# A change to a kernel

A Trainium2 kernel in Tile for eight cores. Each change is traced through the code before it is run; then its result is given, and at the end why.

## The inputs

From the reference program:

~~~python
D_MODEL = 1024
BATCH = 1
SEQ = 256
DEPTH = 1
N_HEADS_ATTN = 8
HEAD_DIM = 64
ATTN_WIDTH = N_HEADS_ATTN * HEAD_DIM
MOBA_BLOCK = 256
MOBA_TOPK = 3
Q_CHUNK = 32
ROPE_THETA = 500000.0
ROT_DIM = HEAD_DIM // 4
CONV_WIDTH = 512
CONV_K = 3
N_BRANCH = 2
IN_COLS = 3 * ATTN_WIDTH + 3 * CONV_WIDTH + N_BRANCH * D_MODEL
N_GROUPS = 4
EXPERTS_PER_GROUP = 8
N_EXPERTS = N_GROUPS * EXPERTS_PER_GROUP
TOPK_IN_GROUP = 2
D_EXPERT = 512
MOE_BLOCK = 128
N_MOD = 6
EPS = 1e-6
kernel_name = "hybrid_moba_shortconv_hmoe_block"
_drawn_inputs = setup_float32
def setup_float32(seed: int = 0) -> dict:
    key = jax.random.key(0)
    ks = jax.random.split(key, 24)
    L, D = DEPTH, D_MODEL
    f32 = jnp.float32
    nrm = lambda k, shape, s: jax.random.normal(k, shape, f32) * s
    return {
        "x": nrm(ks[0], (BATCH, SEQ, D), 1.0),
        "c": nrm(ks[1], (BATCH, D), 1.0),
        "w_ada": nrm(ks[2], (L, D, N_MOD * D), 0.5 * D ** -0.5),
        "b_ada": nrm(ks[3], (L, N_MOD * D), 0.02),
        "g_norm1": 1.0 + nrm(ks[4], (L, D), 0.02),
        "g_norm2": 1.0 + nrm(ks[5], (L, D), 0.02),
        "w_in": nrm(ks[6], (L, D, IN_COLS), D ** -0.5),
        "g_q": 1.0 + nrm(ks[7], (L, HEAD_DIM), 0.02),
        "g_k": 1.0 + nrm(ks[8], (L, HEAD_DIM), 0.02),
        "conv_w": nrm(ks[9], (L, CONV_K, CONV_WIDTH), CONV_K ** -0.5),
        "conv_b": nrm(ks[10], (L, CONV_WIDTH), 0.02),
        "w_pa": nrm(ks[11], (L, ATTN_WIDTH, D), ATTN_WIDTH ** -0.5),
        "w_pb": nrm(ks[12], (L, CONV_WIDTH, D), CONV_WIDTH ** -0.5),
        "w_o": nrm(ks[13], (L, D, D), D ** -0.5),
        "w_rg": nrm(ks[14], (L, D, N_GROUPS), D ** -0.5),
        "b_rg": nrm(ks[15], (L, N_GROUPS), 0.01),
        "w_re": nrm(ks[16], (L, D, N_EXPERTS), D ** -0.5),
        "b_re": nrm(ks[17], (L, N_EXPERTS), 0.01),
        "w1": nrm(ks[18], (L, N_EXPERTS, D, D_EXPERT), D ** -0.5),
        "w3": nrm(ks[19], (L, N_EXPERTS, D, D_EXPERT), D ** -0.5),
        "w2": nrm(ks[20], (L, N_EXPERTS, D_EXPERT, D), D_EXPERT ** -0.5),
    }
def setup_float32(seed=0):
    import zlib
    import numpy as np
    out = dict(_drawn_inputs(seed))
    spreads = {}
    factors = {'g_norm1': 5.427,
     'g_norm2': 27.151,
     'g_q': 64.0,
     'g_k': 64.0,
     'conv_b': 54.474,
     'b_rg': 200.0,
     'b_re': 64.0}
    for name, (base, spread) in spreads.items():
        noise = np.random.default_rng([zlib.crc32(name.encode()), seed]).standard_normal(out[name].shape)
        drawn = base * np.exp(spread * noise) if base else spread * noise
        out[name] = __import__('jax').numpy.asarray(drawn.astype(out[name].dtype))
    for name, factor in factors.items():
        out[name] = (out[name] * factor).astype(out[name].dtype)
    return out
def setup_inputs():
    return {k: jnp.asarray(v).astype(jnp.bfloat16) for k, v in setup_float32(0).items()}
~~~

## The kernel

This version passes the check below. Parts that the changes do not touch are left out, as marked.

~~~python
import numpy as np
import concourse.bass as bass
import concourse.tile as tile
from concourse import mybir
ALL = ("core_a", "core_b", "hbm")
BF = mybir.dt.bfloat16
F16 = mybir.dt.float16
F32 = mybir.dt.float32
I32 = mybir.dt.int32
AF = mybir.ActivationFunctionType
ALU = mybir.AluOpType
AX = mybir.AxisListType
EPS = 1e-6
CAP = 32
PIECES = ((0, 512), (512, 256), (768, 256))
WIN = 6
ET = mybir.EngineType
ENGINES = (ET.Pool, ET.Activation, ET.PE, ET.DVE, ET.SP)
GROUPS = [list(range(8))]
def input_shard_spec():
    return {
        "w_ada": (None, None, ALL),
# ... lines 23 to 33 left out
    }
def _const_tables():
    p = np.arange(128)
    pos = np.arange(256, dtype=np.float32)
    inv = (np.float32(500000.0) ** (-np.arange(0, 16, 2, dtype=np.float32) / np.float32(16))).astype(np.float32)
    ang = pos[:, None] * inv[None, :]
    cos, sin = np.cos(ang).astype(np.float32), np.sin(ang).astype(np.float32)
    both = np.concatenate([a.reshape(2, 128, 8).transpose(1, 0, 2).reshape(128, 16) for a in (cos, sin)], axis=1)
    return np.ascontiguousarray(both.astype(np.float32))
def kernel(tc, ins, outs):
# ... lines 44 to 49 left out
    with (tc.sbuf_pool(name="sb", bufs=1) as sb, tc.psum_pool(name="ps", bufs=4) as ps,
          tc.psum_pool(name="ph", bufs=4) as ph):
        def T(shape, dt, name):
            return sb.tile(shape, dt, name=name)
        early = tc.sbuf_pool(name="early", bufs=1)
        early_p = early.__enter__()
        def TE(shape, dt, name):
            return early_p.tile(shape, dt, name=name)
        def P(shape, dt, name):
            return ps.tile(shape, dt, name=name, tag="bank")
        def PH(shape, dt, name):
            return ph.tile(shape, dt, name=name, tag="hold")
        class Ordered:
            def __init__(self, engine):
                self.engine = engine
            def __getattr__(self, name):
                f = getattr(self.engine, name)
                def call(*args, **kwargs):
                    i = f(*args, **kwargs)
                    self.last = tc.keep_in_program_order(i)
                    return i
                return call
        sp = Ordered(nc.sync)
        dma = sp.dma_start
        vec = Ordered(nc.vector)
# ... lines 75 to 77 left out
        mm = pe.matmul
        tr = pe.transpose
        def after(i, j):
            tc.add_manual_dep(i.ins, j.ins.name,
                              mybir.DependencyInfo(mybir.DependencyClass.Sync, mybir.DependencyReason.DATA),
                              reason="order of loads")
        def mask(m, bits):
            vec.tensor_scalar(m.bitcast(I32), m.bitcast(I32), bits, None, op0=ALU.bitwise_and)
        act.preload_act_table_set("natural_log_exp_and_others")
# ... lines 87 to 91 left out
        win = TE([128, 8, 640], BF, "win")
        win_v = ins["w_in"][0].rearrange("(k p) c -> p k c", p=128)
        grow = T([1, 128], BF, "grow")
        crow = T([4, 64], BF, "crow")
        con = T([128, table.shape[1]], F32, "con")
        wro = T([128, 36], BF, "wro")
        wr = T([128, 8, 36], BF, "wr")
        def load_win64(j):
            return dma(out=win[:, :, 64 * j:64 * j + 64], in_=win_v[:, :, bass.ds(pid * 64 + 512 * j, 64)])
        def load_wada(i):
            return dma(out=wada[:, 2 * i:2 * i + 2, :], in_=wada_v[:, 2 * i:2 * i + 2, :])
        dma(out=xt[:, 0, :], in_=ins["x"][0, 0:128, :])
        dma(out=rows[0:8, :], in_=ins["c"][0].rearrange("(k p) -> k p", p=128))
        dma(out=xt[:, 1, :], in_=ins["x"][0, 128:256, :])
        dma(out=rows[8:14, :], in_=ins["b_ada"][0].rearrange("(k p) -> k p", p=128))
        load_wada(0)
        dma(out=rowsg[0:8, :], in_=ins["g_norm1"][0].rearrange("(k p) -> k p", p=128))
        load_wada(1)
        dma(out=rowsg[8:16, :], in_=ins["g_norm2"][0].rearrange("(k p) -> k p", p=128))
        load_wada(2)
        load_wada(3)
        dma(out=grow[:, 0:64], in_=ins["g_q"][0:1, :])
        dma(out=grow[:, 64:128], in_=ins["g_k"][0:1, :])
        for j in (1, 0, 2, 3):
            load_win64(j)
        dma(out=wro[:, 0:4], in_=ins["w_rg"][0])
        dma(out=wro[:, 4:36], in_=ins["w_re"][0])
        dma(out=crow[0:3, :], in_=ins["conv_w"][0])
        dma(out=crow[3:4, :], in_=ins["conv_b"][0:1, :])
        identf = T([128, 128], F32, "identf")
        identb = T([128, 128], BF, "identb")
# ... lines 123 to 131 left out
        pool.memset(trib[:], 0.0)
        pool.affine_select(out=trib[:], in_=trib[:], compare_op=ALU.is_ge, fill=-1e30, base=0,
                           pattern=[[-1, 128]], channel_multiplier=1)
        UO = T([128, 256], BF, "UO")
        pool.memset(UO[:], 1.0)
        pool.affine_select(out=UO[:, 0:128], in_=UO[:, 0:128], compare_op=ALU.is_ge, fill=0.0, base=0,
                           pattern=[[1, 128]], channel_multiplier=-1)
        onesb = T([128, 128], BF, "onesb")
        pool.memset(onesb[:], 1.0)
        onesf = T([128, 32], F32, "onesf")
        pool.memset(onesf[:], 1.0)
        epsc = T([128, 1], F32, "epsc")
        pool.memset(epsc[:], EPS)
        X = T([32, 32, 32], BF, "X")
        pool.tensor_copy(X[:], identf[0:32, 0:32].unsqueeze(2).to_broadcast([32, 32, 32]))
        u = T([128, 258], F32, "u")
        pool.memset(u[0:64, 0:2], 0.0)
        Wc = T([128, 8, 256], BF, "Wc")
        st = T([128, 6], F32, "st")
        pool.memset(st[:], 0.0)
        kc = T([128, 6], F32, "kc")
        for i, v in enumerate((1.04 * 512, 1.04 * 256, 1.04, 4.16, 1.0, 1.0)):
            pool.memset(kc[:, i:i + 1], v)
        SM = T([6, 8], F32, "SM")
        mod_s = T([128, 6], F32, "mod_s")
        mod = T([128, 8, 6], F32, "mod")
        yab = T([64, 8, 256], F16, "yab")
        YAB = T([128, 8, 256], F16, "YAB")
        YA = YAB[0:64]
        PP = T([128, 4, 8, 128], F16, "PP")
        part = [PP[:, i] for i in range(2)]
        PR = [PP[:, 2 + i] for i in range(2)]
        FR = [T([128, 8, 128], F32, "FR%d" % i) for i in range(2)]
# ... lines 165 to 167 left out
        H2 = T([128, 2, 1024], BF, "H2")
        CW = T([128, 2, 36], F32, "CW")
        X1S = T([128, 2, 128], BF, "X1S")
        NP = range(len(PIECES))
        ys = [T([128, w], BF, "ys%d" % n) for n, (_, w) in enumerate(PIECES)]
        YR = [T([128, 8, w // 8], BF, "YR%d" % n) for n, (_, w) in enumerate(PIECES)]
        os_ = [T([128, 2, w // 8], BF, "os%d" % n) for n, (_, w) in enumerate(PIECES)]
        OA = [T([128, 2, 8, w // 8], BF, "OA%d" % n) for n, (_, w) in enumerate(PIECES)]
        L = slice(0, 64)
        with tc.collective(replica_groups=GROUPS,
                           shared_outs=[t[:] for t in (mod, wr, H2, CW, X1S, *FR, *YR, *OA)] + [YA, SM[:], *PR],
                           sems=16) as cc:
            s_mod, s_w, s_s, s_a, s_p0, s_p1, s_h, s_c, s_x, s_y0, s_y1, s_y2, s_o0, s_o1, s_o2, s_f = cc.sems
            bc = cc.remote_dma_broadcast_einops
            colp = P([128, 14], BF, "colp")
            tr(colp[:], rows[:], identb[0:14, 0:14])
            cols = T([128, 30], F32, "cols")
            vec.tensor_copy(cols[:, 0:14], colp[:])
            th = T([128, 8], F32, "th")
            act.activation(th[:], cols[:, 0:8], AF.Exp, scale=-1.0)
            vec.tensor_scalar(th[:], th[:], 1.0, None, op0=ALU.add)
            vec.reciprocal(th[:], th[:])
# ... lines 190 to 200 left out
            modp = P([128, 6], F32, "modp")
            def modp_mm(k):
                for i in range(6):
                    m = mm(modp[:, i:i + 1], lhsT=wada[:, k, 128 * i:128 * i + 128], rhs=sc[:, k:k + 1],
                           start=(k == 0 and i == 0), stop=(k == 7), skip_group_check=True)
                return m
            def x_tr(t):
                for k in range(8):
                    tr(tp[k // 4][:, k % 4, 128 * t:128 * t + 128], xn[:, t, 128 * k:128 * k + 128], identh[:])
# ... lines 210 to 219 left out
            vec.tensor_add(mod_s[:], modp[:], cols[:, 8:14])
            i1 = bc(mod[:], mod_s[:], remote_sem=s_mod, repeat="R p f -> S p R f")
            iw = bc(wr[:], wro[:], remote_sem=s_w, repeat="R p f -> S p R f")
            after(dma(out=con[:], in_=con_d[:]), gate)
            for j in (5, 4):
                load_win64(j)
            wp = T([64, 8, 256], BF, "wp")
            with tc.If(branch < 4) as cmp:
                nc.sync.dma_start(out=wp[:], in_=ins["w_pa"][0].rearrange("(r p) c -> p r c", p=64))
            with cmp.Else():
                nc.sync.dma_start(out=wp[:], in_=ins["w_pb"][0].rearrange("(r p) c -> p r c", p=64))
            wo = T([128, 2, 8, 128], BF, "wo")
            dma(out=wo[:], in_=ins["w_o"][0].rearrange("(b p) (k c) -> p b k c", p=128, c=128))
            last = [dma(out=win[:, 4 * i:4 * i + 4, 384:640],
                        in_=win_v[:, 4 * i:4 * i + 4, bass.ds(pid * 256 + 3072, 256)]) for i in range(2)]
            brow = T([1, 36], BF, "brow")
            dma(out=brow[:, 0:4], in_=ins["b_rg"][0:1, :])
            dma(out=brow[:, 4:36], in_=ins["b_re"][0:1, :])
            def wload(out_, in_):
                i = dma(out=out_, in_=in_)
                if len(last) >= WIN:
                    after(i, last[-WIN])
                last.append(i)
# ... lines 243 to 264 left out
            xoT = T([128, 8, 32], F32, "xoT")
            act.copy(xoT[:], xoT_p[:])
            colg = P([128, 16], BF, "colg")
            tr(colg[:], rowsg[:], identb[0:16, 0:16])
            vec.tensor_copy(cols[:, 14:30], colg[:])
            grp = P([128, 128], F32, "grp")
            mm(grp[:], lhsT=onesb[0:1, :], rhs=grow[:], start=True, stop=True)
            grb = T([128, 2, 64], F32, "grb")
            act.copy(grb[:], grp[:].rearrange("p (a d) -> p a d", a=2))
            cc.wait_inc(s_mod, i1, acquire=[mod[:]])
            modf = mod[:].rearrange("p r f -> p (r f)")
            A1 = T([128, 8], F32, "A1")
            vec.scalar_tensor_tensor(A1[:], modf[:, 8:16], 1.0, cols[:, 14:22], op0=ALU.add, op1=ALU.mult)
            hT = TE([128, 8, 256], F16, "hT")
            KO = (0, 4, 1, 5, 2, 6, 3, 7)
            for k in KO:
                if k >= 4:
                    act.activation(hT[:, k, :], tp[k // 4][:, k % 4, :], AF.Identity, scale=A1[:, k:k + 1], bias=modf[:, k:k + 1])
                else:
                    vec.tensor_scalar(hT[:, k, :], tp[k // 4][:, k % 4, :], A1[:, k:k + 1], modf[:, k:k + 1],
                                      op0=ALU.mult, op1=ALU.add)
            vec.tensor_reduce(st[:, 4:5], modf[:, 16:24], axis=AX.X, op=ALU.max, apply_absolute_value=True)
            pool.tensor_mul(st[:, 4:5], st[:, 4:5], st[:, 4:5])
            A2 = T([128, 8], F32, "A2")
            vec.scalar_tensor_tensor(A2[:], modf[:, 32:40], 1.0, cols[:, 22:30], op0=ALU.add, op1=ALU.mult)
            qkvp = P([128, 2, 192], F32, "qkvp")
            for k in KO:
                for t in range(2):
                    mm(qkvp[:, t, :], lhsT=hT[:, k, 128 * t:128 * t + 128], rhs=win[:, k, 0:192],
                       start=(k == 0 and t == 0), stop=(k == 7), skip_group_check=True)
            cvx = PH([128, 2, 256], F32, "cvx")
            cvb = PH([128, 256], F32, "cvb")
            for k in range(8):
                for (a_, j) in ((0, 0), (1, 2)):
                    mm(cvx[L, a_, :], lhsT=win[:, k, 192 + 64 * j:256 + 64 * j], rhs=hT[:, k, :],
                       start=(k == 0 and a_ == 0), stop=(k == 7), skip_group_check=True)
            for k in range(8):
                mm(cvb[L], lhsT=win[:, k, 256:320], rhs=hT[:, k, :], start=(k == 0), stop=(k == 7))
            ccp = P([128, 4], BF, "ccp")
            tr(ccp[L, :], crow[:], identb[0:4, 0:4])
            gram = P([128, 2, 128], F32, "gram")
            for c2 in range(2):
                for r in range(8):
                    w = wp[:, r, 128 * c2:128 * c2 + 128]
                    mm(gram[:, 0, :], lhsT=w, rhs=w, start=(c2 == 0 and r == 0), stop=(c2 == 1 and r == 7), skip_group_check=True)
            for c2 in range(2):
                for k in range(8):
                    mm(gram[:, 1, :], lhsT=wo[:, c2, k, :], rhs=wo[:, c2, k, :], start=False, stop=(c2 == 1 and k == 7), skip_group_check=True)
            qk_ps = qkvp[:, :, 0:128].rearrange("p t (a d) -> p t a d", a=2)
            sq = T([128, 2, 2, 64], F32, "sq")
            act.activation(sq[:], qk_ps, AF.Square)
            qg = T([128, 2, 2, 64], F32, "qg")
            vec.tensor_mul(qg[:], qk_ps, grb[:].unsqueeze(1).to_broadcast([128, 2, 2, 64]))
            qss = T([128, 4], F32, "qss")
            vec.tensor_reduce(qss[:], sq[:].rearrange("p t a d -> p (t a) d"), axis=AX.X, op=ALU.add)
            scratch = Wc[:].rearrange("p a b -> p (a b)")[:, 0:256]
            sqs = T([64, 4], F32, "sqs")
            act.activation(scratch[:, 0:128].rearrange("p (t d) -> p t d", t=2), qkvp[:, :, 128:192], AF.Square, accum_out=st[:, 2:3])
            act.activation(scratch[L], cvx[L, 0, :], AF.Square, accum_out=sqs[:, 0:1])
            rq = T([128, 2, 2], F32, "rq")
            rqf = rq[:].rearrange("p t a -> p (t a)")
            act.activation(rqf, qss[:], AF.Ln, scale=1.0 / 64, bias=epsc[:])
            act.activation(rqf, rqf, AF.Exp, scale=-0.5)
            q16 = qg[:].rearrange("p t a d -> p (t a) d")[:, :, 0:16].rearrange("p f (h d) -> p f h d", h=2)
            ra = T([128, 4, 2, 8], F32, "ra")
            rb = T([128, 4, 2, 8], F32, "rb")
            c4v = c4.rearrange("p (f d) -> p f d", f=4).unsqueeze(2).to_broadcast([128, 4, 2, 8])
            s4v = s4.rearrange("p (f d) -> p f d", f=4).unsqueeze(2).to_broadcast([128, 4, 2, 8])
            vec.tensor_mul(ra[:], q16, c4v)
# ... lines 334 to 336 left out
            kr = T([128, 2, 64], F32, "kr")
            vec.tensor_mul(kr[:], qg[:, :, 1, :], rq[:, :, 1:2].to_broadcast([128, 2, 64]))
            rq8 = T([128, 2], F32, "rq8")
            vec.tensor_scalar(rq8[:], rq[:, :, 0], 0.125, None, op0=ALU.mult)
            act.activation(scratch[L], cvx[L, 1, :], AF.Square, accum_out=sqs[:, 1:2])
            act.activation(scratch[L], cvb[L], AF.Square, accum_out=sqs[:, 2:3])
            cc4 = T([128, 4], F32, "cc4")
            vec.tensor_copy(cc4[L], ccp[L])
            vec.tensor_reduce(st[:, 0:2], gram[:], axis=AX.X, op=ALU.max)
            c24 = T([64, 4], F32, "c24")
            pool.tensor_mul(c24[:], cc4[L], cc4[L])
            pool.tensor_add(c24[:, 0:1], c24[:, 0:1], c24[:, 1:2])
            pool.tensor_add(c24[:, 0:1], c24[:, 0:1], c24[:, 2:3])
            pool.tensor_mul(sqs[:, 3:4], sqs[:, 0:1], sqs[:, 1:2])
            pool.tensor_mul(sqs[:, 3:4], sqs[:, 3:4], c24[:, 0:1])
            pool.tensor_add(sqs[:, 3:4], sqs[:, 3:4], c24[:, 3:4])
            pool.tensor_mul(st[L, 3:4], sqs[:, 3:4], sqs[:, 2:3])
            xbs = T([128, 256], F32, "xbs")
            act.copy(xbs[L], cvx[L, 0, :])
            qT_p = P([64, 256], F32, "qT_p")
            kT_p = P([64, 256], F32, "kT_p")
            for t in range(2):
                tr(qT_p[:, 128 * t:128 * t + 128], qg[:, t, 0, :], identf[:])
            for t in range(2):
                tr(kT_p[:, 128 * t:128 * t + 128], kr[:, t, :], identf[:])
            qT = T([64, 256], F32, "qT")
            kT = T([64, 256], F32, "kT")
            act.copy(qT[:], qT_p[:])
            vec.tensor_copy(kT[:], kT_p[:])
            stp = P([6, 128], F32, "stp")
            tr(stp[:], st[:], identf[:])
            smx = T([6, 1], F32, "smx")
            vec.tensor_reduce(smx[:], stp[:], axis=AX.X, op=ALU.max)
            ism = bc(SM[:], smx[:], remote_sem=s_s, repeat="R p f -> S p (R f)")
            scp = P([128, 3, 128], F32, "scp")
            mm(scp[:, 0, :], lhsT=identb[:], rhs=trib[:], start=True, stop=False, skip_group_check=True)
            mm(scp[:, 2, :], lhsT=identb[:], rhs=trib[:], start=False, stop=False, skip_group_check=True)
            mm(scp[:, 0, :], lhsT=qT[:, 0:128], rhs=kT[:, 0:128], start=False, stop=True, skip_group_check=True)
            mm(scp[:, 1:3, :], lhsT=qT[:, 128:256], rhs=kT[:], start=False, stop=True, skip_group_check=True)
            y0 = T([128, 256], F32, "y0")
            vec.tensor_mul(u[L, 2:258], cvx[L, 1, :], xbs[L])
            gtp = PH([128, 2, 256], F32, "gtp")
            for j in (1, 0):
                for k in range(8):
                    mm(gtp[:, j, :], lhsT=win[:, k, 384 + 128 * j:512 + 128 * j], rhs=hT[:, k, :],
                       start=(k == 0 and j == 1), stop=(k == 7), skip_group_check=True)
            cc.wait_inc(s_s, ism, acquire=[SM[:]])
            gmx = T([6, 1], F32, "gmx")
            gm_ = P([128, 6], F32, "gm_")
            early.__exit__(None, None, None)
            late = tc.sbuf_pool(name="late", bufs=1, reuse_waits="tile")
            late_p = late.__enter__()
            W2 = late_p.tile([128, 4, 4, 1024], BF, name="W2")
# ... lines 390 to 404 left out
            pn = T([128, 3, 128], BF, "pn")
            act.activation(pex[:, 0, :], scp[:, 0, :], AF.Exp, scale=rq8[:, 0:1], bias=nmx[:, 0:1], accum_out=den[:, 0:1])
            act.activation(pex[:, 1:3, :], scp[:, 1:3, :], AF.Exp, scale=rq8[:, 1:2], bias=nmx[:, 1:2], accum_out=den[:, 1:2])
            vec.tensor_scalar(y0[L], u[L, 2:258], cc4[L, 2:3], cc4[L, 3:4], op0=ALU.mult, op1=ALU.add)
            vec.scalar_tensor_tensor(y0[L], u[L, 1:257], cc4[L, 1:2], y0[L], op0=ALU.mult, op1=ALU.add)
            vec.scalar_tensor_tensor(y0[L], u[L, 0:256], cc4[L, 0:1], y0[L], op0=ALU.mult, op1=ALU.add)
            vec.reciprocal(den[:], den[:])
            vec.tensor_scalar(pn[:, 0, :], pex[:, 0, :], den[:, 0:1], None, op0=ALU.mult)
            vec.tensor_scalar(pn[:, 1:3, :], pex[:, 1:3, :], den[:, 1:2], None, op0=ALU.mult)
            vec.tensor_reduce(gmx[:], SM[:], axis=AX.X, op=ALU.max)
            mm(gm_[:], lhsT=gmx[:].to_broadcast([6, 128]), rhs=identf[0:6, 0:6], start=True, stop=True)
            gmb = T([128, 6], F32, "gmb")
            sb2 = T([128, 3], F32, "sb2")
            rb2 = T([128, 3], F32, "rb2")
            rys = T([128, 1], F32, "rys")
            pT_p = P([128, 3, 128], BF, "pT_p")
            for b in range(3):
                tr(pT_p[:, b, :], pn[:, b, :], identb[:])
            pT = T([128, 3, 128], BF, "pT")
            vec.tensor_mul(gmb[:], gm_[:], kc[:])
            vec.tensor_add(sb2[:, 0:1], gmb[:, 2:3], gmb[:, 3:4])
            vec.tensor_mul(sb2[:, 1:2], sb2[:, 0:1], gmb[:, 0:1])
            vec.tensor_scalar(sb2[:, 2:3], sb2[:, 1:2], gmb[:, 1:2], gmb[:, 4:5], op0=ALU.mult, op1=ALU.mult)
            vec.tensor_scalar(sb2[:], sb2[:], 1e-30, None, op0=ALU.max)
            vec.tensor_scalar(sb2[:].bitcast(I32), sb2[:].bitcast(I32), 1, 0x7F800000, op0=ALU.logical_shift_right,
                              op1=ALU.bitwise_and)
            vec.reciprocal(rb2[:], sb2[:])
            vec.tensor_scalar(rys[:], rb2[:, 0:1], 2.0 ** -49, None, op0=ALU.mult)
            vec.tensor_copy(pT[:], pT_p[:])
            vec.scalar_tensor_tensor(yab[:, 4], y0[L], rys[L], cvb[L], op0=ALU.mult, op1=ALU.mult)
            act.copy(yab[:, 5], yab[:, 4])
            pool.tensor_copy(yab[:, 6:8], yab[:, 4:5].to_broadcast([64, 2, 256]))
            for i in range(2):
                yap = P([64, 256], F32, "yap")
                mm(yap[:, 0:128], lhsT=vsb[:, 0, :], rhs=pT[:, 0, :], start=True, stop=True)
                mm(yap[:, 128:256], lhsT=vsb[:, 0, :], rhs=pT[:, 1, :], start=True, stop=False)
                mm(yap[:, 128:256], lhsT=vsb[:, 1, :], rhs=pT[:, 2, :], start=False, stop=True)
                yap2 = yap[:].unsqueeze(1).to_broadcast([64, 2, 256])
                if i == 0:
                    act.activation(yab[:, 0:2], yap2, AF.Copy, scale=rys[L])
                else:
                    vec.tensor_scalar(yab[:, 2:4], yap2, rys[L], None, op0=ALU.mult)
            ia = bc(YA, yab[:], remote_sem=s_a, rearrange="R p S f -> S p R f")
            gt = T([128, 2, 256], F32, "gt")
            for j in (1, 0):
                act.activation(gt[:, j], gtp[:, j], AF.Exp, scale=-1.0)
                act.activation(gt[:, j], gt[:, j], AF.Ln, bias=onesf[:, 0:1])
                act.activation(gt[:, j], gt[:, j], AF.Exp, scale=-1.0)
            wrf = T([128, 8, 36], F32, "wrf")
            cc.wait_inc(s_w, iw, acquire=[wr[:]])
            vec.tensor_copy(wrf[:], wr[:])
            browf = T([1, 36], F32, "browf")
            vec.tensor_copy(browf[:], brow[:])
            shb = T([128, 8, 32], F32, "shb")
            vec.tensor_copy(shb[:], modf[:, 24:32].unsqueeze(2).to_broadcast([128, 8, 32]))
            lbp = P([32, 36], F32, "lbp")
            for k in range(8):
                mm(lbp[:], lhsT=shb[:, k, :], rhs=wrf[:, k, :], start=(k == 0), stop=False)
            mm(lbp[:], lhsT=onesf[0:1, :], rhs=browf[:], start=False, stop=True)
            lb = T([32, 36], F32, "lb")
            act.copy(lb[:], lbp[:])
            gs = T([128, 8], F32, "gs")
            rsm = T([128, 1], F32, "rsm")
            xsc = T([128, 1], F32, "xsc")
            vec.tensor_mul(rsm[:], rb2[:, 1:2], sb2[:, 0:1])
            vec.tensor_scalar(gs[:], modf[:, 16:24], sb2[:, 1:2], rb2[:, 2:3], op0=ALU.mult, op1=ALU.mult)
            vec.tensor_scalar(xsc[:], sb2[:, 2:3], 2.0 ** 49, None, op0=ALU.mult)
            cc.wait_inc(s_a, ia, acquire=[YA])
            pa = P([128, 2, 256], F32, "pa")
            m16 = T([128, 2, 256], F16, "m16")
            for c2 in range(2):
                for r in range(8):
                    mm(pa[:, c2, :], lhsT=wp[:, r, 128 * c2:128 * c2 + 128], rhs=YA[:, r, :], start=(r == 0), stop=(r == 7))
                vec.scalar_tensor_tensor(m16[:, c2], pa[:, c2], rsm[:], gt[:, c2], op0=ALU.mult, op1=ALU.mult)
            pps = [PH([128, 2, 256], F32, "pp%d" % g) for g in range(4)]
            for c2 in range(2):
                for k in range(8):
                    mm(pps[k // 2][:, k % 2, :], lhsT=wo[:, c2, k, :], rhs=m16[:, c2], start=(c2 == 0 and k % 2 == 0),
                       stop=(c2 == 1), skip_group_check=True)
            ip = []
            for k in range(8):
# ... lines 486 to 514 left out
            for g in range(2):
                cc.wait_inc((s_p0, s_p1)[g], ip[g], acquire=[PR[g]])
                K = slice(4 * g, 4 * g + 4)
                r4 = T([128, 4, 128], F32, "r4_%d" % g)
# ... lines 519 to 563 left out
            act.copy(x1v[:, :, 64:128].rearrange("p s (a d) -> p s a d", a=2),
                     x1p[:, 512:1024].rearrange("p (a s d) -> p s a d", a=2, s=8))
            cc.wait_inc(s_c, ic, acquire=[CW[:]])
            mask = T([128, 2, 32], BF, "mask")
            vec.tensor_tensor(mask[:], CW[:, :, 0:32], CW[:, :, 33:34].to_broadcast([128, 2, 32]), op=ALU.is_ge)
# ... lines 569 to 600 left out
            vec.tensor_mul(pmT[:], pTp[:], mT[:])
            cc.wait_inc(s_h, ih, acquire=[H2[:]])
            xg = T([128, 8, 128], BF, "xg")
            xgp = [PH([128, 4, 128], F32, "xgp%d" % g) for g in range(2)]
# ... lines 605 to 612 left out
            for i in loads:
                if i.ins.engine in before:
                    tc.add_manual_dep(i.ins, before[i.ins.engine].ins.name,
# ... lines 616 to 650 left out
            sl = late_p.tile([128, 512], F32, name="sl")
# ... lines 652 to 655 left out
            for f2 in range(2):
                F = slice(256 * f2, 256 * f2 + 256)
# ... lines 658 to 667 left out
            s_y, s_o = (s_y0, s_y1, s_y2), (s_o0, s_o1, s_o2)
            def down(n, behind=None):
                c0, w = PIECES[n]
                yp = PH([128, w], F32, "yp%d" % n)
                for f in range(4):
                    for e in range(4):
                        mm(yp[32 * e:32 * e + 32, :], lhsT=hidT[:, f, 32 * e:32 * e + 32],
                           rhs=W2[:, e, f, c0:c0 + w], start=(f == 0), stop=(f == 3))
                vec.tensor_mul(ys[n][:], yp[:], g2r[:, c0:c0 + w])
                if behind is not None:
                    after(pool.tensor_copy(ys[n][:, 0:1], ys[n][:, 0:1]), behind)
                iy[n] = bc(YR[n][:], ys[n][:].rearrange("p (s d) -> p s d", s=8), remote_sem=s_y[n],
                           rearrange="R p S f -> S p R f")
            def combine(n):
                c0, w = PIECES[n]
                cc.wait_inc(s_y[n], iy[n], acquire=[YR[n][:]])
                io = 0
                for h in range(2):
# ... lines 686 to 689 left out
                    io += bc(OA[n][:, h], os_[n][:, h], remote_sem=s_o[n], repeat="R p f -> S p R f")
                cc.wait_inc(s_o[n], io, acquire=[OA[n][:]])
                dma(out=out[0, :, c0:c0 + w].rearrange("(h p) d -> p h d", h=2),
                    in_=OA[n][:].rearrange("p h r d -> p h (r d)"))
            down(0, last[-5])
            for h in range(2):
                ix += bc(X1S[:, h, :], x1t[hq[h], :], remote_sem=s_x, rearrange="R p (S d) -> S (R p) d")
            cc.wait_inc(s_x, ix, acquire=[X1S[:]])
            with tc.If(over > CAP):
                ov = T([128, 2, 4], F32, "ov")
                vec.scalar_tensor_tensor(ov[:], posm[:, :, bass.ds(pid * 4, 4)], float(CAP), exo[:], op0=ALU.is_gt, op1=ALU.mult)
                Hn = H2
                HT = YAB[:].rearrange("p a b -> p (a b)")[:, 0:2048].bitcast(BF).rearrange("p (k t) -> p k t", k=8)
# ... lines 703 to 739 left out
                for h in range(2):
# ... lines 741 to 743 left out
                    fi += bc(FR[h][:], part[:, h], remote_sem=s_f, rearrange="R p S f -> S p R f")
                cc.wait_inc(s_f, fi, acquire=[FR[0][:], FR[1][:]])
                for h in range(2):
                    for r in range(1, 8):
# ... lines 748 to 756 left out
~~~

## The check

Each version is built for the chip and then run in the instruction-level simulator with its race detector on. The run must end, and the outputs must be finite and agree with the reference within bounds. A version can fail by a data race, a semaphore race, a deadlock, NaN or inf, wrong values, a read of memory that it has not written, or a refusal by the build. The simulator fills memory that was never written with NaN and refuses most reads of bytes that still belong to an earlier tile. Tile gives a tile its slot at its first write; tiles of one tag take their slots in the order in which the code first writes them, while other ready work may be reordered; a deadlock over slots is found when the kernel is built. The race detector takes semaphore waits and drains, with what follows from them, as order. Queue order serves between TensorE's matmuls and transposes, except in the row-tile case below; on another engine it does not order a compute instruction's write after an earlier compute instruction's read, whatever the distance. It also counts as data races, when nothing orders them, two engines on one PSUM bank and 32-partition quadrant, reads included; two matmuls from different row tiles of one tiling mode into one bank and quadrant; and two Pool instructions in which different Q7 cores both read or both write the same 16 partitions, the cores being counted from each operand's start partition. A wait on an engine's compute instruction covers its earlier compute instructions. Most reads of SBUF or PSUM bytes last written under another tensor's name are refused, padding included.

## Change 1, to the kernel above

~~~diff
--- before.py
+++ after.py
@@ -138,8 +138,9 @@
                            pattern=[[1, 128]], channel_multiplier=-1)
         onesb = T([128, 128], BF, "onesb")
         pool.memset(onesb[:], 1.0)
-        onesf = T([128, 32], F32, "onesf")
-        pool.memset(onesf[:], 1.0)
+        onesf128 = T([128, 128], F32, "onesf128")
+        pool.memset(onesf128[:], 1.0)
+        onesf = onesf128[:, 0:32]
         epsc = T([128, 1], F32, "epsc")
         pool.memset(epsc[:], EPS)
         X = T([32, 32, 32], BF, "X")
@@ -147,12 +148,12 @@
         u = T([128, 258], F32, "u")
         pool.memset(u[0:64, 0:2], 0.0)
         Wc = T([128, 8, 256], BF, "Wc")
-        st = T([128, 6], F32, "st")
-        pool.memset(st[:], 0.0)
-        kc = T([128, 6], F32, "kc")
-        for i, v in enumerate((1.04 * 512, 1.04 * 256, 1.04, 4.16, 1.0, 1.0)):
-            pool.memset(kc[:, i:i + 1], v)
-        SM = T([6, 8], F32, "SM")
+        st = T([128, 1], F32, "st")
+        gst = T([128, 2], F32, "gst")
+        tiny = T([128, 1], F32, "tiny")
+        pool.memset(tiny[:], 1e-30)
+        SM = T([1, 8], F32, "SM")
+        SG = T([2, 8], F32, "SG")
         mod_s = T([128, 6], F32, "mod_s")
         mod = T([128, 8, 6], F32, "mod")
         yab = T([64, 8, 256], F16, "yab")
@@ -175,9 +176,9 @@
         OA = [T([128, 2, 8, w // 8], BF, "OA%d" % n) for n, (_, w) in enumerate(PIECES)]
         L = slice(0, 64)
         with tc.collective(replica_groups=GROUPS,
-                           shared_outs=[t[:] for t in (mod, wr, H2, CW, X1S, *FR, *YR, *OA)] + [YA, SM[:], *PR],
-                           sems=16) as cc:
-            s_mod, s_w, s_s, s_a, s_p0, s_p1, s_h, s_c, s_x, s_y0, s_y1, s_y2, s_o0, s_o1, s_o2, s_f = cc.sems
+                           shared_outs=[t[:] for t in (mod, wr, H2, CW, X1S, *FR, *YR, *OA)] + [YA, SM[:], SG[:], *PR],
+                           sems=17) as cc:
+            s_mod, s_w, s_s, s_g, s_a, s_p0, s_p1, s_h, s_c, s_x, s_y0, s_y1, s_y2, s_o0, s_o1, s_o2, s_f = cc.sems
             bc = cc.remote_dma_broadcast_einops
             colp = P([128, 14], BF, "colp")
             tr(colp[:], rows[:], identb[0:14, 0:14])
@@ -225,9 +226,9 @@
                 load_win64(j)
             wp = T([64, 8, 256], BF, "wp")
             with tc.If(branch < 4) as cmp:
-                nc.sync.dma_start(out=wp[:], in_=ins["w_pa"][0].rearrange("(r p) c -> p r c", p=64))
+                dma(out=wp[:], in_=ins["w_pa"][0].rearrange("(r p) c -> p r c", p=64))
             with cmp.Else():
-                nc.sync.dma_start(out=wp[:], in_=ins["w_pb"][0].rearrange("(r p) c -> p r c", p=64))
+                dma(out=wp[:], in_=ins["w_pb"][0].rearrange("(r p) c -> p r c", p=64))
             wo = T([128, 2, 8, 128], BF, "wo")
             dma(out=wo[:], in_=ins["w_o"][0].rearrange("(b p) (k c) -> p b k c", p=128, c=128))
             last = [dma(out=win[:, 4 * i:4 * i + 4, 384:640],
@@ -271,6 +272,15 @@
             mm(grp[:], lhsT=onesb[0:1, :], rhs=grow[:], start=True, stop=True)
             grb = T([128, 2, 64], F32, "grb")
             act.copy(grb[:], grp[:].rearrange("p (a d) -> p a d", a=2))
+            ccp = P([128, 4], BF, "ccp")
+            tr(ccp[L, :], crow[:], identb[0:4, 0:4])
+            cc4 = T([128, 4], F32, "cc4")
+            vec.tensor_copy(cc4[L], ccp[L])
+            c24 = T([64, 4], F32, "c24")
+            pool.tensor_mul(c24[:], cc4[L], cc4[L])
+            pool.tensor_add(c24[:, 0:1], c24[:, 0:1], c24[:, 1:2])
+            pool.tensor_add(c24[:, 0:1], c24[:, 0:1], c24[:, 2:3])
+            pool.tensor_scalar(c24[:], c24[:], 4.16, None, op0=ALU.mult)
             cc.wait_inc(s_mod, i1, acquire=[mod[:]])
             modf = mod[:].rearrange("p r f -> p (r f)")
             A1 = T([128, 8], F32, "A1")
@@ -283,8 +293,6 @@
                 else:
                     vec.tensor_scalar(hT[:, k, :], tp[k // 4][:, k % 4, :], A1[:, k:k + 1], modf[:, k:k + 1],
                                       op0=ALU.mult, op1=ALU.add)
-            vec.tensor_reduce(st[:, 4:5], modf[:, 16:24], axis=AX.X, op=ALU.max, apply_absolute_value=True)
-            pool.tensor_mul(st[:, 4:5], st[:, 4:5], st[:, 4:5])
             A2 = T([128, 8], F32, "A2")
             vec.scalar_tensor_tensor(A2[:], modf[:, 32:40], 1.0, cols[:, 22:30], op0=ALU.add, op1=ALU.mult)
             qkvp = P([128, 2, 192], F32, "qkvp")
@@ -298,18 +306,6 @@
                 for (a_, j) in ((0, 0), (1, 2)):
                     mm(cvx[L, a_, :], lhsT=win[:, k, 192 + 64 * j:256 + 64 * j], rhs=hT[:, k, :],
                        start=(k == 0 and a_ == 0), stop=(k == 7), skip_group_check=True)
-            for k in range(8):
-                mm(cvb[L], lhsT=win[:, k, 256:320], rhs=hT[:, k, :], start=(k == 0), stop=(k == 7))
-            ccp = P([128, 4], BF, "ccp")
-            tr(ccp[L, :], crow[:], identb[0:4, 0:4])
-            gram = P([128, 2, 128], F32, "gram")
-            for c2 in range(2):
-                for r in range(8):
-                    w = wp[:, r, 128 * c2:128 * c2 + 128]
-                    mm(gram[:, 0, :], lhsT=w, rhs=w, start=(c2 == 0 and r == 0), stop=(c2 == 1 and r == 7), skip_group_check=True)
-            for c2 in range(2):
-                for k in range(8):
-                    mm(gram[:, 1, :], lhsT=wo[:, c2, k, :], rhs=wo[:, c2, k, :], start=False, stop=(c2 == 1 and k == 7), skip_group_check=True)
             qk_ps = qkvp[:, :, 0:128].rearrange("p t (a d) -> p t a d", a=2)
             sq = T([128, 2, 2, 64], F32, "sq")
             act.activation(sq[:], qk_ps, AF.Square)
@@ -319,8 +315,7 @@
             vec.tensor_reduce(qss[:], sq[:].rearrange("p t a d -> p (t a) d"), axis=AX.X, op=ALU.add)
             scratch = Wc[:].rearrange("p a b -> p (a b)")[:, 0:256]
             sqs = T([64, 4], F32, "sqs")
-            act.activation(scratch[:, 0:128].rearrange("p (t d) -> p t d", t=2), qkvp[:, :, 128:192], AF.Square, accum_out=st[:, 2:3])
-            act.activation(scratch[L], cvx[L, 0, :], AF.Square, accum_out=sqs[:, 0:1])
+            act.activation(scratch[:, 0:128].rearrange("p (t d) -> p t d", t=2), qkvp[:, :, 128:192], AF.Square, scale=1.02, accum_out=st[:])
             rq = T([128, 2, 2], F32, "rq")
             rqf = rq[:].rearrange("p t a -> p (t a)")
             act.activation(rqf, qss[:], AF.Ln, scale=1.0 / 64, bias=epsc[:])
@@ -338,19 +333,6 @@
             vec.tensor_mul(kr[:], qg[:, :, 1, :], rq[:, :, 1:2].to_broadcast([128, 2, 64]))
             rq8 = T([128, 2], F32, "rq8")
             vec.tensor_scalar(rq8[:], rq[:, :, 0], 0.125, None, op0=ALU.mult)
-            act.activation(scratch[L], cvx[L, 1, :], AF.Square, accum_out=sqs[:, 1:2])
-            act.activation(scratch[L], cvb[L], AF.Square, accum_out=sqs[:, 2:3])
-            cc4 = T([128, 4], F32, "cc4")
-            vec.tensor_copy(cc4[L], ccp[L])
-            vec.tensor_reduce(st[:, 0:2], gram[:], axis=AX.X, op=ALU.max)
-            c24 = T([64, 4], F32, "c24")
-            pool.tensor_mul(c24[:], cc4[L], cc4[L])
-            pool.tensor_add(c24[:, 0:1], c24[:, 0:1], c24[:, 1:2])
-            pool.tensor_add(c24[:, 0:1], c24[:, 0:1], c24[:, 2:3])
-            pool.tensor_mul(sqs[:, 3:4], sqs[:, 0:1], sqs[:, 1:2])
-            pool.tensor_mul(sqs[:, 3:4], sqs[:, 3:4], c24[:, 0:1])
-            pool.tensor_add(sqs[:, 3:4], sqs[:, 3:4], c24[:, 3:4])
-            pool.tensor_mul(st[L, 3:4], sqs[:, 3:4], sqs[:, 2:3])
             xbs = T([128, 256], F32, "xbs")
             act.copy(xbs[L], cvx[L, 0, :])
             qT_p = P([64, 256], F32, "qT_p")
@@ -362,12 +344,17 @@
             qT = T([64, 256], F32, "qT")
             kT = T([64, 256], F32, "kT")
             act.copy(qT[:], qT_p[:])
+            for i in range(2):
+                act.activation(scratch[L], cvx[L, i, :], AF.Square, accum_out=sqs[:, i:i + 1])
+            act.activation(scratch[L], cvb[L], AF.Square, accum_out=sqs[:, 2:3])
+            pool.tensor_mul(sqs[:, 3:4], sqs[:, 0:1], sqs[:, 1:2])
+            pool.tensor_mul(sqs[:, 3:4], sqs[:, 3:4], c24[:, 0:1])
+            pool.tensor_add(sqs[:, 3:4], sqs[:, 3:4], c24[:, 3:4])
+            pool.tensor_mul(sqs[:, 3:4], sqs[:, 3:4], sqs[:, 2:3])
+            pool.tensor_add(st[L], st[L], sqs[:, 3:4])
             vec.tensor_copy(kT[:], kT_p[:])
-            stp = P([6, 128], F32, "stp")
-            tr(stp[:], st[:], identf[:])
-            smx = T([6, 1], F32, "smx")
-            vec.tensor_reduce(smx[:], stp[:], axis=AX.X, op=ALU.max)
-            ism = bc(SM[:], smx[:], remote_sem=s_s, repeat="R p f -> S p (R f)")
+            for k in range(8):
+                mm(cvb[L], lhsT=win[:, k, 256:320], rhs=hT[:, k, :], start=(k == 0), stop=(k == 7))
             scp = P([128, 3, 128], F32, "scp")
             mm(scp[:, 0, :], lhsT=identb[:], rhs=trib[:], start=True, stop=False, skip_group_check=True)
             mm(scp[:, 2, :], lhsT=identb[:], rhs=trib[:], start=False, stop=False, skip_group_check=True)
@@ -375,14 +362,22 @@
             mm(scp[:, 1:3, :], lhsT=qT[:, 128:256], rhs=kT[:], start=False, stop=True, skip_group_check=True)
             y0 = T([128, 256], F32, "y0")
             vec.tensor_mul(u[L, 2:258], cvx[L, 1, :], xbs[L])
-            gtp = PH([128, 2, 256], F32, "gtp")
-            for j in (1, 0):
+            stp = P([1, 128], F32, "stp")
+            tr(stp[:], st[:], identf[:])
+            gtp = [P([128, 256], F32, "gtp%d" % j) for j in range(2)]
+            def gate_mm(j):
                 for k in range(8):
-                    mm(gtp[:, j, :], lhsT=win[:, k, 384 + 128 * j:512 + 128 * j], rhs=hT[:, k, :],
-                       start=(k == 0 and j == 1), stop=(k == 7), skip_group_check=True)
-            cc.wait_inc(s_s, ism, acquire=[SM[:]])
-            gmx = T([6, 1], F32, "gmx")
-            gm_ = P([128, 6], F32, "gm_")
+                    mm(gtp[j][:], lhsT=win[:, k, 384 + 128 * j:512 + 128 * j], rhs=hT[:, k, :], start=(k == 0), stop=(k == 7))
+            gate_mm(0)
+            gate_mm(1)
+            gram = P([128, 2, 128], F32, "gram")
+            for c2 in range(2):
+                for r in range(8):
+                    w = wp[:, r, 128 * c2:128 * c2 + 128]
+                    mm(gram[:, 0, :], lhsT=w, rhs=w, start=(c2 == 0 and r == 0), stop=(c2 == 1 and r == 7), skip_group_check=True)
+            for c2 in range(2):
+                for k in range(8):
+                    mm(gram[:, 1, :], lhsT=wo[:, c2, k, :], rhs=wo[:, c2, k, :], start=False, stop=(c2 == 1 and k == 7), skip_group_check=True)
             early.__exit__(None, None, None)
             late = tc.sbuf_pool(name="late", bufs=1, reuse_waits="tile")
             late_p = late.__enter__()
@@ -406,48 +401,50 @@
             act.activation(pex[:, 0, :], scp[:, 0, :], AF.Exp, scale=rq8[:, 0:1], bias=nmx[:, 0:1], accum_out=den[:, 0:1])
             act.activation(pex[:, 1:3, :], scp[:, 1:3, :], AF.Exp, scale=rq8[:, 1:2], bias=nmx[:, 1:2], accum_out=den[:, 1:2])
             vec.tensor_scalar(y0[L], u[L, 2:258], cc4[L, 2:3], cc4[L, 3:4], op0=ALU.mult, op1=ALU.add)
+            smx = T([1, 1], F32, "smx")
+            vec.tensor_reduce(smx[:], stp[:], axis=AX.X, op=ALU.max)
+            ism = bc(SM[:], smx[:], remote_sem=s_s, repeat="R p f -> S p (R f)")
             vec.scalar_tensor_tensor(y0[L], u[L, 1:257], cc4[L, 1:2], y0[L], op0=ALU.mult, op1=ALU.add)
             vec.scalar_tensor_tensor(y0[L], u[L, 0:256], cc4[L, 0:1], y0[L], op0=ALU.mult, op1=ALU.add)
             vec.reciprocal(den[:], den[:])
             vec.tensor_scalar(pn[:, 0, :], pex[:, 0, :], den[:, 0:1], None, op0=ALU.mult)
             vec.tensor_scalar(pn[:, 1:3, :], pex[:, 1:3, :], den[:, 1:2], None, op0=ALU.mult)
-            vec.tensor_reduce(gmx[:], SM[:], axis=AX.X, op=ALU.max)
-            mm(gm_[:], lhsT=gmx[:].to_broadcast([6, 128]), rhs=identf[0:6, 0:6], start=True, stop=True)
-            gmb = T([128, 6], F32, "gmb")
-            sb2 = T([128, 3], F32, "sb2")
-            rb2 = T([128, 3], F32, "rb2")
-            rys = T([128, 1], F32, "rys")
+            vec.tensor_reduce(gst[:], gram[:], axis=AX.X, op=ALU.max)
             pT_p = P([128, 3, 128], BF, "pT_p")
             for b in range(3):
                 tr(pT_p[:, b, :], pn[:, b, :], identb[:])
             pT = T([128, 3, 128], BF, "pT")
-            vec.tensor_mul(gmb[:], gm_[:], kc[:])
-            vec.tensor_add(sb2[:, 0:1], gmb[:, 2:3], gmb[:, 3:4])
-            vec.tensor_mul(sb2[:, 1:2], sb2[:, 0:1], gmb[:, 0:1])
-            vec.tensor_scalar(sb2[:, 2:3], sb2[:, 1:2], gmb[:, 1:2], gmb[:, 4:5], op0=ALU.mult, op1=ALU.mult)
-            vec.tensor_scalar(sb2[:], sb2[:], 1e-30, None, op0=ALU.max)
-            vec.tensor_scalar(sb2[:].bitcast(I32), sb2[:].bitcast(I32), 1, 0x7F800000, op0=ALU.logical_shift_right,
-                              op1=ALU.bitwise_and)
-            vec.reciprocal(rb2[:], sb2[:])
-            vec.tensor_scalar(rys[:], rb2[:, 0:1], 2.0 ** -49, None, op0=ALU.mult)
             vec.tensor_copy(pT[:], pT_p[:])
-            vec.scalar_tensor_tensor(yab[:, 4], y0[L], rys[L], cvb[L], op0=ALU.mult, op1=ALU.mult)
-            act.copy(yab[:, 5], yab[:, 4])
-            pool.tensor_copy(yab[:, 6:8], yab[:, 4:5].to_broadcast([64, 2, 256]))
+            stg = P([2, 128], F32, "stg")
+            tr(stg[:], gst[:], identf[:])
+            smg = T([2, 1], F32, "smg")
+            vec.tensor_reduce(smg[:], stg[:], axis=AX.X, op=ALU.max)
+            isg = bc(SG[:], smg[:], remote_sem=s_g, repeat="R p f -> S p (R f)")
+            cc.wait_inc(s_s, ism, acquire=[SM[:]])
+            yb = T([64, 256], F32, "yb")
+            vec.tensor_mul(yb[:], y0[L], cvb[L])
+            gmx = T([1, 1], F32, "gmx")
+            vec.tensor_reduce(gmx[:], SM[:], axis=AX.X, op=ALU.max)
+            yaps = []
             for i in range(2):
                 yap = P([64, 256], F32, "yap")
                 mm(yap[:, 0:128], lhsT=vsb[:, 0, :], rhs=pT[:, 0, :], start=True, stop=True)
                 mm(yap[:, 128:256], lhsT=vsb[:, 0, :], rhs=pT[:, 1, :], start=True, stop=False)
                 mm(yap[:, 128:256], lhsT=vsb[:, 1, :], rhs=pT[:, 2, :], start=False, stop=True)
-                yap2 = yap[:].unsqueeze(1).to_broadcast([64, 2, 256])
-                if i == 0:
-                    act.activation(yab[:, 0:2], yap2, AF.Copy, scale=rys[L])
-                else:
-                    vec.tensor_scalar(yab[:, 2:4], yap2, rys[L], None, op0=ALU.mult)
+                yaps.append(yap[:].unsqueeze(1).to_broadcast([64, 2, 256]))
+            gm_ = P([128, 1], F32, "gm_")
+            mm(gm_[:], lhsT=onesf128[0:1, :], rhs=gmx[:], start=True, stop=True)
+            rys = T([128, 1], F32, "rys")
+            act.activation(rys[:], gm_[:], AF.Ln, scale=2.0 ** -30, bias=tiny[:])
+            act.activation(rys[:], rys[:], AF.Exp, scale=-0.5)
+            act.activation(yab[:, 0:2], yaps[0], AF.Copy, scale=rys[L])
+            vec.tensor_scalar(yab[:, 4], yb[:], rys[L], None, op0=ALU.mult)
+            vec.tensor_scalar(yab[:, 2:4], yaps[1], rys[L], None, op0=ALU.mult)
+            pool.tensor_scalar(yab[:, 5:8], yb[:].unsqueeze(1).to_broadcast([64, 3, 256]), rys[L], None, op0=ALU.mult)
             ia = bc(YA, yab[:], remote_sem=s_a, rearrange="R p S f -> S p R f")
             gt = T([128, 2, 256], F32, "gt")
             for j in (1, 0):
-                act.activation(gt[:, j], gtp[:, j], AF.Exp, scale=-1.0)
+                act.activation(gt[:, j], gtp[j][:], AF.Exp, scale=-1.0)
                 act.activation(gt[:, j], gt[:, j], AF.Ln, bias=onesf[:, 0:1])
                 act.activation(gt[:, j], gt[:, j], AF.Exp, scale=-1.0)
             wrf = T([128, 8, 36], F32, "wrf")
@@ -463,19 +460,38 @@
             mm(lbp[:], lhsT=onesf[0:1, :], rhs=browf[:], start=False, stop=True)
             lb = T([32, 36], F32, "lb")
             act.copy(lb[:], lbp[:])
+            gmod = T([128, 1], F32, "gmod")
+            vec.tensor_reduce(gmod[:], modf[:, 16:24], axis=AX.X, op=ALU.max, apply_absolute_value=True)
+            gmT = P([1, 128], F32, "gmT")
+            tr(gmT[:], gmod[:], identf[:])
+            gmx2 = T([1, 2], F32, "gmx2")
+            vec.tensor_reduce(gmx2[:, 0:1], gmT[:], axis=AX.X, op=ALU.max)
+            gmb = P([128, 4], F32, "gmb")
+            mm(gmb[:, 2:3], lhsT=onesf128[0:1, :], rhs=gmx2[:, 0:1], start=True, stop=True)
+            cc.wait_inc(s_g, isg, acquire=[SG[:]])
+            gmg = T([2, 1], F32, "gmg")
+            vec.tensor_reduce(gmg[:], SG[:], axis=AX.X, op=ALU.max)
+            mm(gmb[:, 0:2], lhsT=gmg[:].to_broadcast([2, 128]), rhs=identf[0:2, 0:2], start=True, stop=True)
+            r3 = T([128, 3], F32, "r3")
+            act.activation(r3[:, 0:1], gmb[:, 0:1], AF.Ln, scale=1.04 * 512, bias=tiny[:])
+            act.activation(r3[:, 1:2], gmb[:, 1:2], AF.Ln, scale=1.04 * 256, bias=tiny[:])
+            act.activation(r3[:, 0:2], r3[:, 0:2], AF.Exp, scale=-0.5)
+            vec.tensor_scalar(r3[:, 2:3], gmb[:, 2:3], 1e-30, None, op0=ALU.max)
+            vec.reciprocal(r3[:, 2:3], r3[:, 2:3])
+            rsm = r3[:, 0:1]
             gs = T([128, 8], F32, "gs")
-            rsm = T([128, 1], F32, "rsm")
+            vec.tensor_scalar(gs[:], modf[:, 16:24], r3[:, 1:2], r3[:, 2:3], op0=ALU.mult, op1=ALU.mult)
             xsc = T([128, 1], F32, "xsc")
-            vec.tensor_mul(rsm[:], rb2[:, 1:2], sb2[:, 0:1])
-            vec.tensor_scalar(gs[:], modf[:, 16:24], sb2[:, 1:2], rb2[:, 2:3], op0=ALU.mult, op1=ALU.mult)
-            vec.tensor_scalar(xsc[:], sb2[:, 2:3], 2.0 ** 49, None, op0=ALU.mult)
+            vec.tensor_mul(xsc[:], rys[:], r3[:, 0:1])
+            vec.tensor_scalar(xsc[:], xsc[:], r3[:, 1:2], r3[:, 2:3], op0=ALU.mult, op1=ALU.mult)
+            vec.reciprocal(xsc[:], xsc[:])
             cc.wait_inc(s_a, ia, acquire=[YA])
             pa = P([128, 2, 256], F32, "pa")
             m16 = T([128, 2, 256], F16, "m16")
             for c2 in range(2):
                 for r in range(8):
                     mm(pa[:, c2, :], lhsT=wp[:, r, 128 * c2:128 * c2 + 128], rhs=YA[:, r, :], start=(r == 0), stop=(r == 7))
-                vec.scalar_tensor_tensor(m16[:, c2], pa[:, c2], rsm[:], gt[:, c2], op0=ALU.mult, op1=ALU.mult)
+                vec.scalar_tensor_tensor(m16[:, c2], pa[:, c2], rsm, gt[:, c2], op0=ALU.mult, op1=ALU.mult)
             pps = [PH([128, 2, 256], F32, "pp%d" % g) for g in range(4)]
             for c2 in range(2):
                 for k in range(8):
~~~

### Trace

1. The hunks in order.
 - `onesf` becomes a view of `onesf128` [128,128].
 - `st` shrinks to [128,1]; `gst`, `tiny`, `SM` [1,8] and `SG` [2,8] are declared; `kc` goes.
 - The collective gets 17 semaphores, with `s_g` fourth.
 - The `wp` loads go through `dma`.
 - `ccp`, `cc4` and `c24` move up, and `c24` is scaled by 4.16 on Pool.
 - The modulation maximum leaves `st`.
 - The `cvb` matmuls, `ccp` and `gram` leave their old place.
 - The `qkvp` square uses `scale=1.02` and writes `st`.
 - The squares of `cvx` and `cvb` move behind `act.copy(qT...)`, and the `cvb` matmuls follow `vec.tensor_copy(kT...)`.
 - `stp` becomes [1,128]; `gtp` becomes two tiles of tag "bank"; `gram` follows them.
 - Two broadcasts replace one; `rys` comes from `gm_`; `yab` is filled differently.
 - `gmod`, `gmT`, `gmb`, `r3` and `xsc` are rebuilt late.

2. Are the constant rows written under their own names? `pool.memset(onesf128[:], 1.0)` fills all 128 columns, and `onesf` is a slice of that tile, so `onesf[:, 0:1]` and `onesf[0:1, :]` read written bytes. `tiny` is filled by its own memset. Closed by those two lines.

3. Is `st` complete without its memset? `act.activation(..., qkvp[:, :, 128:192], AF.Square, scale=1.02, accum_out=st[:])` covers 128 partitions and one column. Pool then adds `sqs[:, 3:4]` into `st[L]`, and the transpose reads [128,1] into [1,128]. The shapes agree, and 1.02 squared is 1.0404, matching the old 1.04. Closed by the accumulator's extent.

4. Do the semaphores match? The unpack lists `s_mod, s_w, s_s, s_g, s_a, s_p0, s_p1, s_h, s_c, s_x`, three `s_y`, three `s_o` and `s_f`: 10 + 3 + 3 + 1 = 17. `s_s` is raised by `ism` alone and `s_g` by `isg` alone, each waited on once with its own tile acquired. `SG[:]` is in `shared_outs`. Closed by the count and the two waits.

5. Are the early Pool operations legal? `c24` reads `cc4[L]`, which is SBUF, copied from PSUM by `vec.tensor_copy(cc4[L], ccp[L])`. The later Pool operations read `sqs`, `c24`, `st`, `yb` and `rys`, all in SBUF. The Trainium skill's PSUM page bars Pool from PSUM; none of these touches it. Closed.

6. Is `cvb` written before it is read? The tile is named by `cvb = PH([128, 256], F32, "cvb")`. The diff deletes the matmuls that stood just after the `cvx` loop:
 `mm(cvb[L], lhsT=win[:, k, 256:320], rhs=hT[:, k, :], start=(k == 0), stop=(k == 7))`.
 They come back below `vec.tensor_copy(kT[:], kT_p[:])`. Between those places stands `act.activation(scratch[L], cvb[L], AF.Square, accum_out=sqs[:, 2:3])`.

7. The trips by hand. The `cvx` loop at k=0, k=4 and k=7 writes only `cvx[L, 0, :]` and `cvx[L, 1, :]`, in another tile. Squares i=0 and i=1 read those, which are written. The third square reads `cvb` partitions 0–63, 256 fp32 values each. Up to that line the printed code holds no write under the name `cvb`. The eight matmuls k=0, ..., 4, ..., 7 stand later in the code, so dependency tracking sees a read and then a write; the matmul must follow the square, not feed it.

8. Can reordering put the matmuls first? The read appears first in traced order, so the edge is a write after a read. Nothing turns it into a producer. The tile gets its slot at its first write, which is the matmul at k=0, so at the square there is not even a settled bank. The bytes would be those of an earlier "hold" tile or never written. This happens on every schedule. The value would also flow into `sqs[:, 3:4]`, `st`, `SM` and `rys`.

9. Do the "bank" slots suffice? `ps` has `bufs=4`. First writes run `scp`, `stp`, `gtp0`, `gtp1`, `gram`, `pT_p`, `stg`, `yap`, `yap`, `gm_`. `gtp0` and `gtp1` are held until `act.activation(gt[:, j], gtp[j][:], AF.Exp, scale=-1.0)`. That leaves two slots: `gram` and `pT_p` are free after the `gst` reduction and the `pT` copy, and `stg` is free after `smg`. The two `yap` tiles then take both.

10. What does `gm_` need? A fifth slot. The `yap` tiles are released by the `yab[:, 0:2]` and `yab[:, 2:4]` writes, which need `rys`, which needs `gm_`. The `gtp` tiles are released by ScalarE exponentials written after the `rys` activations. If `act` is an `Ordered` wrapper like `vec` (its definition is left out), those exponentials cannot pass, and the four held slots and `gm_` wait on each other. This is a second fault, reached later in the code than step 7 and dependent on an unprinted line.

11. The late scalars. `mm(gmb[:, 2:3], ...)` with start, then `mm(gmb[:, 0:2], ...)` with start: by the skill's PSUM page the second start clears written bits and not data, and nothing accumulates later, so column 2 survives. `gmb` column 3 is never read. `r3` has all three columns written before use. Closed by those lines.

12. The new `yab` fill: slots 0–1, 2–3, 4 and 5–7 cover all eight. `yb` is complete from `y0[L]` and `cvb[L]`, and by then the matmuls have run. Closed by the slice bounds.

13. Weighing: step 7 is certain on every order and stands earliest in traced order. Step 10 is a likely slot cycle, which would surface at build if the builder let the earlier read through. The remaining checks close. The forecast is a refused read of `cvb` before its first write, with the slot deadlock as the main alternative.

Verdict before the run: it reads memory that it has not written, or goes out of bounds (chance of passing: 3 in 100).

### Result

The version deadlocked.

~~~text
concourse.bass_interp.DeadlockException: Deadlock detected!
Tile gm__666 (needed by I-667, InstMatmult from kernel.py::68) is waiting for a slot of tag 'bank' of pool 'ps' (bufs=4); all of that tag's slots are held by gtp0_533, gtp1_534, yap_658, yap_662.
If the tiles on a line above must be live at the same time, raise bufs= for their tag or give some of them another tag.
Core 0, ins I-669, InstActivation from kernel.py::68 deadlocked waiting for instruction I-667, InstMatmult from kernel.py::68 to complete in instruction I-669
Core 0, ins I-670, InstActivation from kernel.py::68 deadlocked waiting for instruction I-669, InstActivation from kernel.py::68 to complete in instruction I-670
Core 0, ins I-674, InstTensorScalarPtr from kernel.py::443 deadlocked waiting for instruction I-670, InstActivation from kernel.py::68 to complete in instruction I-674
Core 0, ins I-675, InstRemoteDMABroadcastHostgenTriggerAnt from kernel.py::444 deadlocked waiting for instruction I-672, InstTensorScalarPtr from kernel.py::68 to complete in instruction I-675
Core 0, ins I-675, InstRemoteDMABroadcastHostgenTriggerAnt from kernel.py::444 deadlocked waiting for instruction I-674, InstTensorScalarPtr from kernel.py::443 to complete in instruction I-675
Core 0, ins I-675, InstRemoteDMABroadcastHostgenTriggerAnt 
~~~

## Trying a fix

Step 10 found this: `gm__666` is the fifth "bank" tile beside `gtp0_533`, `gtp1_534`, `yap_658` and `yap_662`; `bufs=4`, and I-669 waits for I-667. `gm_` needs a slot elsewhere, and "hold" likely has one free. Step 7's early read of `cvb` must be mended too.

~~~diff
--- before.py
+++ after.py
@@ -345,4 +345,6 @@
             kT = T([64, 256], F32, "kT")
             act.copy(qT[:], qT_p[:])
+            for k in range(8):
+                mm(cvb[L], lhsT=win[:, k, 256:320], rhs=hT[:, k, :], start=(k == 0), stop=(k == 7))
             for i in range(2):
                 act.activation(scratch[L], cvx[L, i, :], AF.Square, accum_out=sqs[:, i:i + 1])
@@ -354,6 +356,4 @@
             pool.tensor_add(st[L], st[L], sqs[:, 3:4])
             vec.tensor_copy(kT[:], kT_p[:])
-            for k in range(8):
-                mm(cvb[L], lhsT=win[:, k, 256:320], rhs=hT[:, k, :], start=(k == 0), stop=(k == 7))
             scp = P([128, 3, 128], F32, "scp")
             mm(scp[:, 0, :], lhsT=identb[:], rhs=trib[:], start=True, stop=False, skip_group_check=True)
@@ -433,5 +433,5 @@
                 mm(yap[:, 128:256], lhsT=vsb[:, 1, :], rhs=pT[:, 2, :], start=False, stop=True)
                 yaps.append(yap[:].unsqueeze(1).to_broadcast([64, 2, 256]))
-            gm_ = P([128, 1], F32, "gm_")
+            gm_ = PH([128, 1], F32, "gm_")
             mm(gm_[:], lhsT=onesf128[0:1, :], rhs=gmx[:], start=True, stop=True)
             rys = T([128, 1], F32, "rys")
~~~

`gm_` now shares "hold" with `cvx` and `cvb`, so `rys` can be formed, both `yap` tiles are read and their slots return before `lbp`. The `cvb` matmuls precede the square that reads them. The added hold tile is free before the four `pps` need all slots. The risks left are unprinted hold tiles, the `wp` loads now ordered inside the `If` arms, and numerical or race faults in the rebuilt scalars that the deadlock hid. Chance of passing: 77 in 100.

The patched version passed the check.

The run confirms that `gm_` in "hold" ends the slot cycle, and that the guess at a free slot there, which rested partly on left-out lines, holds; the patched version was not run on a chip. The patch cures the fault. It keeps the two `gtp` tiles and gives up the `cvb` matmuls' late place. No run tested the `cvb` move alone. Moving `gtp` back under `PH` is another place to mend.

## Why change 1 failed

The check gives two parts of the rule: a tile gets its slot at its first write, and tiles of one tag are first written in code order. The third is that a slot returns only when every access of its holder is done. A cycle forms when every holder's last read depends on the tile that waits. Before the change, `gtp` stood under `PH`, and `gm_` was written before the `yap` tiles.

For `cvb`, a read that stands before the first write in the code is not fed by it. The old matmuls stood before the squares.

On a chip. The build stops while the instructions are being ordered, so no program exists and nothing reaches a chip.

The trace in hindsight. Steps 9 and 10 had the fault exactly. Step 13 went wrong by ranking: it put step 7 first because `act.activation(scratch[L], cvb[L], AF.Square, accum_out=sqs[:, 2:3])` stands earlier in the code. The check's text says that a deadlock over slots is found when the kernel is built, while unwritten bytes, which the simulator fills with NaN, and bytes of an earlier tile, which it refuses, are met only when it runs. So the slot cycle comes first, wherever it stands. Step 13 did weigh a stop at build, but only if the builder let the read through; the printed message does not name `cvb`.

Step 10 called the order of `act` unprinted and left it as a condition; `vec = Ordered(nc.vector)` and the `Ordered` class made it probable, and the message bears it out: the `rys` activations I-669 and I-670 come from kernel.py::68, the wrapper's line `i = f(*args, **kwargs)`.

The early read of `cvb` was a second fault in the code, whose result was not run. The patched version does not have it: there the eight `cvb` matmuls stand before the squares.

To carry over. When a change moves tiles into a shared tag, or reorders first writes within one, count the tag's slots at each first write and follow what every holder's last read waits for, the engine's program order included where the kernel keeps it, as the `Ordered` wrapper does here. Rank a slot cycle, found at build, above a bad read that only a run would meet.
